# A change to a kernel

A Trainium2 kernel in Tile. Each change is traced through the code before it is run; then its result is given, and at the end why.

## The inputs

From the reference program:

~~~python
D_MODEL = 1024
BATCH = 1
SEQ = 256
DEPTH = 1
SSM_WIDTH = D_MODEL // 2
SSM_GROUP = 16
SSM_GROUPS = SSM_WIDTH // SSM_GROUP
SSM_STATE = 64
DT_MIN = 1e-3
DT_MAX = 1e-1
ATTN_HEADS = 8
HEAD_DIM = 64
ATTN_WIDTH = ATTN_HEADS * HEAD_DIM
MOBA_BLOCK = 256
MOBA_TOPK = 3
Q_CHUNK = 16
D_FF = 4 * D_MODEL
RMS_EPS = 1e-6
NEG_INF = -1e30
IN_COLS = SSM_WIDTH + 3 * ATTN_WIDTH + 2 * D_MODEL
kernel_name = "hybrid_s5_moba_gated_block"
_drawn_inputs = setup_inputs
def setup_inputs(seed: int = 0) -> dict:
    key = jax.random.key(seed)
    ks = jax.random.split(key, 24)
    f32 = jnp.float32
    def nrm(k, shape, scale):
        return jax.random.normal(k, shape, f32) * scale
    def gain(k):
        return 1.0 + 0.01 * jax.random.normal(k, (DEPTH, D_MODEL), f32)
    x = jax.random.normal(ks[0], (BATCH, SEQ, D_MODEL), f32)
    lam_re = -0.5 + 0.01 * jax.random.normal(ks[1], (DEPTH, SSM_GROUPS, SSM_STATE), f32)
    lam_im = (math.pi * jnp.arange(SSM_STATE, dtype=f32))[None, None, :] \
        + 0.01 * jax.random.normal(ks[2], (DEPTH, SSM_GROUPS, SSM_STATE), f32)
    log_dt = jax.random.uniform(ks[3], (DEPTH, SSM_GROUPS), f32,
                                minval=math.log(DT_MIN), maxval=math.log(DT_MAX))
    return {
        "x": x,
        "g_pre_mix": gain(ks[4]),
        "w_in": nrm(ks[5], (DEPTH, D_MODEL, IN_COLS), D_MODEL ** -0.5),
        "lam_re": lam_re,
        "lam_im": lam_im,
        "log_dt": log_dt,
        "b_re": nrm(ks[6], (DEPTH, SSM_GROUPS, SSM_STATE, SSM_GROUP), (2 * SSM_GROUP) ** -0.5),
        "b_im": nrm(ks[7], (DEPTH, SSM_GROUPS, SSM_STATE, SSM_GROUP), (2 * SSM_GROUP) ** -0.5),
        "c_re": nrm(ks[8], (DEPTH, SSM_GROUPS, SSM_GROUP, SSM_STATE), (2 * SSM_STATE) ** -0.5),
        "c_im": nrm(ks[9], (DEPTH, SSM_GROUPS, SSM_GROUP, SSM_STATE), (2 * SSM_STATE) ** -0.5),
        "d_skip": nrm(ks[10], (DEPTH, SSM_WIDTH), 1.0),
        "w_glu": nrm(ks[11], (DEPTH, SSM_WIDTH, SSM_WIDTH), SSM_WIDTH ** -0.5),
        "b_glu": nrm(ks[12], (DEPTH, SSM_WIDTH), 0.01),
        "w_branch_a": nrm(ks[13], (DEPTH, SSM_WIDTH, D_MODEL), SSM_WIDTH ** -0.5),
        "w_branch_b": nrm(ks[14], (DEPTH, ATTN_WIDTH, D_MODEL), ATTN_WIDTH ** -0.5),
        "w_out": nrm(ks[15], (DEPTH, D_MODEL, D_MODEL), D_MODEL ** -0.5),
        "g_post_mix": gain(ks[16]),
        "g_pre_ffn": gain(ks[17]),
        "w_ff1": nrm(ks[18], (DEPTH, D_MODEL, D_FF), D_MODEL ** -0.5),
        "w_ff2": nrm(ks[19], (DEPTH, D_FF, D_MODEL), D_FF ** -0.5),
        "g_post_ffn": gain(ks[20]),
    }
def setup_inputs(seed=0):
    import zlib
    import numpy as np
    out = dict(_drawn_inputs(seed))
    spreads = {}
    factors = {'g_pre_mix': 5.971,
     'lam_re': 200.0,
     'b_glu': 62.422,
     'g_post_mix': 200.0,
     'g_pre_ffn': 200.0,
     'g_post_ffn': 200.0,
     'lam_im': 35.56,
     'log_dt': 40.056,
     'b_re': 50.28,
     'b_im': 50.416,
     'c_re': 50.008,
     'c_im': 49.168}
    for name, (base, spread) in spreads.items():
        noise = np.random.default_rng([zlib.crc32(name.encode()), seed]).standard_normal(out[name].shape)
        drawn = base * np.exp(spread * noise) if base else spread * noise
        out[name] = __import__('jax').numpy.asarray(drawn.astype(out[name].dtype))
    for name, factor in factors.items():
        out[name] = (out[name] * factor).astype(out[name].dtype)
    return out
~~~

## The kernel

This version passes the check below.

~~~python
from contextlib import ExitStack
import numpy as np
import concourse.bass as bass
import concourse.tile as tile
from concourse import mybir
from concourse._compat import with_exitstack
F32 = mybir.dt.float32
F32R = mybir.dt.float32r
I32 = mybir.dt.int32
AF = mybir.ActivationFunctionType
ALU = mybir.AluOpType
AX = mybir.AxisListType
PSUM = bass.MemoryType.PSUM
P = 128
T = 256
D = 1024
KT = D // P
NI = 16
L = 4
NB = T // L
EPS = 1e-6
NEG = -1e30
MAGIC = 12582912.0
TWO_PI = 6.283185307179586
C1 = 6.28125
C2 = 0.0019350051879882812
C3 = 3.019916e-07
C23 = TWO_PI - C1
PI_IN = 3.1415925
HALVES = ((slice(0, 64), slice(0, 16)), (slice(64, 128), slice(16, 32)))
def bcast(t, n):
    return t.unsqueeze(2).to_broadcast([P, t.shape[1], n])
def interleave(*gens):
    gens = list(gens)
    while gens:
        for g in list(gens):
            if next(g, "end") == "end":
                gens.remove(g)
def pair_b(t):
    return t.unsqueeze(1).to_broadcast([P, 2, T])
class Background:
    def __init__(self):
        self.tasks = []
        self.now = 0
    def add(self, gen):
        self.tasks.append([gen, 0])
    def run(self, budget):
        self.now += 1
        for t in list(self.tasks):
            while budget > 0 and t[1] <= self.now:
                c = next(t[0], None)
                if c is None:
                    self.tasks.remove(t)
                    break
                if isinstance(c, tuple):
                    t[1] = self.now + c[1]
                else:
                    budget -= c
    def finish(self, gen):
        for t in list(self.tasks):
            if t[0] is gen:
                for _ in gen:
                    pass
                self.tasks.remove(t)
@with_exitstack
def tile_hybrid_block(ctx, tc, a, out, taps=None):
    nc = tc.nc
    ctx.enter_context(tc.manual_schedule())
    taps = taps or {}
    def tap(name, t):
        if name in taps:
            nc.sync.dma_start(out=taps[name], in_=t)
    const = ctx.enter_context(tc.tile_pool(name="const", bufs=1))
    wts = ctx.enter_context(tc.tile_pool(name="wts", bufs=1))
    small = ctx.enter_context(tc.tile_pool(name="small", bufs=2))
    ps_acc = ctx.enter_context(tc.tile_pool(name="ps_acc", bufs=4, space=PSUM))
    ps_aux = ctx.enter_context(tc.tile_pool(name="ps_aux", bufs=4, space=PSUM))
    def acc():
        t = ps_acc.tile([P, 2, T], F32, name="acc")
        return t
    def aux(shape=(P, 2, T)):
        t = ps_aux.tile(list(shape), F32, name="aux", tag="aux")
        return t
    W_IN = ("ssm", "k", "q", "v", "ga0", "ga1", "gb0", "gb1")
    srcs = {n: a["w_in"][c] for c, n in enumerate(W_IN)}
    srcs.update(glu=a["w_glu"], ba0=a["w_ba"][0], ba1=a["w_ba"][1], bb0=a["w_bb"][0], bb1=a["w_bb"][1],
                wo0=a["w_out"][0], wo1=a["w_out"][1])
    G = 8
    for g in range(G):
        srcs["ff1_%d" % g] = a["w_ff1"][g]
        srcs["ff2_%d" % g] = a["w_ff2"][g]
    order = list(W_IN) + ["bb0", "glu", "bb1", "ba0", "ba1", "wo0", "wo1", "ff1_0"]
    for g in range(1, G):
        order += ["ff1_%d" % g, "ff2_%d" % (g - 1)]
    order.append("ff2_%d" % (G - 1))
    pieces = []
    for n in order:
        flat = srcs[n].rearrange("p k n -> p (k n)")
        pieces += [flat[:, c:c + 1024] for c in range(0, flat.shape[1], 1024)]
    RAW, HL, BUDGET = 3, 5, 1.6
    raws, hls = [], []
    bg = Background()
    state = {"i": 0}
    def load(upto):
        while len(raws) < min(upto, len(pieces)):
            j = len(raws)
            raw = wts.tile([P, 1024], F32, name="w_raw", bufs=RAW)
            raws.append(raw)
            for c in ((0, 512), (512, 1024)) if j == 0 else ((0, 1024),):
                nc.sync.dma_start(out=raw[:, c[0]:c[1]], in_=pieces[j][:, c[0]:c[1]])
    def split_piece(upto):
        while len(hls) < min(upto, len(pieces)):
            j = len(hls)
            load(j + 1)
            hi, lo = hl_tiles()
            nc.scalar.activation(hi, raws[j], AF.Copy)
            nc.vector.tensor_sub(lo, raws[j], hi.bitcast(F32))
            load(j + 1 + RAW)
    def hl_tiles():
        hi = wts.tile([P, 1024], F32R, name="w_hi", bufs=HL)
        lo = wts.tile([P, 1024], F32R, name="w_lo", bufs=HL)
        hls.append((hi, lo))
        return hi, lo
    def split_half(j, h):
        hi, lo = hl_tiles() if h == 0 else hls[j]
        cs = slice(512 * h, 512 * h + 512)
        nc.scalar.activation(hi[:, cs], raws[j][:, cs], AF.Copy)
        nc.vector.tensor_sub(lo[:, cs], raws[j][:, cs], hi[:, cs].bitcast(F32))
    def piece(budget=BUDGET, ahead=3):
        i = state["i"]
        state["i"] += 1
        split_piece(i + 1 + ahead)
        bg.run(budget)
        return hls[i]
    def three(o, wh, wl, xh, xl, start, stop):
        nc.tensor.matmul(o, lhsT=wh, rhs=xh, start=start, stop=False)
        nc.tensor.matmul(o, lhsT=wh, rhs=xl, start=False, stop=False)
        nc.tensor.matmul(o, lhsT=wl, rhs=xh, start=False, stop=stop)
    def chunk(kts, xh, xl, get=acc, budget=BUDGET, tail=False):
        ps = [get(), get()]
        for kp in range(kts // 2):
            hi, lo = piece(budget)
            last = kp == kts // 2 - 1
            km = ([(k2, m) for m in range(4) for k2 in range(2)] if tail and last
                  else [(k2, m) for k2 in range(2) for m in range(4)])
            for k2, m in km:
                kt = 2 * kp + k2
                ws = slice(512 * k2 + P * m, 512 * k2 + P * m + P)
                three(ps[m // 2][:, m % 2, :], hi[:, ws], lo[:, ws], xh[:, kt, :], xl[:, kt, :],
                      start=(kt == 0 and m % 2 == 0), stop=(kt == kts - 1 and m % 2 == 1))
        return ps
    spar = const.tile([P, 3, NI], F32, name="spar")
    cols = const.tile([P, 36], F32, name="cols")
    shp = const.tile([P, 448], F32, name="shp")
    dsk = const.tile([32, NI, 32], F32, name="dsk")
    nc.scalar.dma_start(out=cols, in_=a["cols"])
    nc.scalar.dma_start(out=spar, in_=a["spar"])
    nc.gpsimd.dma_start(out=shp, in_=a["shp"])
    nc.gpsimd.dma_start(out=dsk, in_=a["dskip"])
    g_pre, g_post, g_pre_f, g_post_f = (cols[:, 8 * i:8 * i + 8] for i in range(4))
    b_glu = cols[:, 32:36]
    ident = shp[:, 0:128]
    mask = shp[:, 128:384]
    aidx = shp[:, 384:448]
    ones = const.tile([P, 2], F32, name="ones")
    nc.vector.memset(ones, 1.0)
    mhalf = const.tile([P, 2], F32, name="mhalf")
    nc.vector.memset(mhalf, -0.5)
    half_pi = const.tile([P, 1], F32, name="half_pi")
    nc.vector.memset(half_pi, 1.5707963267948966)
    warm = const.tile([P, 1], F32, name="warm")
    nc.scalar.activation(warm, half_pi, AF.Sin)
    def add_sums(ss, sq, first, last):
        for tt in range(2):
            nc.tensor.matmul(ss[:, tt:tt + 1], lhsT=sq[:, tt * P:(tt + 1) * P], rhs=ones[:, 0:1],
                             start=(first and tt == 0), stop=(last and tt == 1))
    def rstd_col(ss):
        ms = small.tile([P, 2], F32, name="ms")
        nc.vector.tensor_scalar(ms, ss, 1.0 / D, EPS, op0=ALU.mult, op1=ALU.add)
        rc = small.tile([P, 2], F32, name="rc", bufs=1)
        nc.gpsimd.tensor_tensor(rc, ms, mhalf, op=ALU.pow)
        return rc
    def rstd_rows(rc):
        pb = aux()
        for tt in range(2):
            nc.tensor.matmul(pb[:, 0, tt * P:(tt + 1) * P], lhsT=rc[:, tt:tt + 1].to_broadcast([P, P]),
                             rhs=ident, start=(tt == 0), stop=(tt == 1))
        return pb[:, 0, :]
    def split(hi, lo, src):
        nc.scalar.activation(hi, src, AF.Copy)
        nc.vector.tensor_sub(lo, src, hi.bitcast(F32))
    gates = ctx.enter_context(tc.tile_pool(name="gates", bufs=1))
    sg = [gates.tile([P, KT, T], F32, name="sg%d" % i) for i in range(2)]
    phase1 = ExitStack()
    qkv = phase1.enter_context(tc.tile_pool(name="qkv", bufs=1))
    qT = qkv.tile([P, 4, T], F32, name="qT")
    kT = qkv.tile([P, 4, T], F32, name="kT")
    v_tok = qkv.tile([P, 2, 512], F32, name="v_tok")
    u = qkv.tile([P, 4, L, NB], F32, name="u", tag="uv")
    xh = qkv.tile([P, KT, T], F32R, name="xh")
    xl = qkv.tile([P, KT, T], F32R, name="xl")
    att = Attention(nc, phase1.enter_context(tc.tile_pool(name="att", bufs=1)), mask, ident, aux)
    s5_pool = ExitStack()
    sp = s5_pool.enter_context(tc.tile_pool(name="s5", bufs=1))
    s5 = S5(nc, sp, aux, ident, aidx, half_pi, dsk, tap)
    s5.load(a["bc"])
    xT = sp.tile([P, KT, T], F32, name="xT", tag="Tl")
    nc.sync.dma_start(out=xT[:, 0, :], in_=a["x"][:, 0, :])
    load(1)
    nc.sync.dma_start(out=xT[:, 1, :], in_=a["x"][:, 1, :])
    for j in range(1, 4):
        nc.sync.dma_start(out=xT[:, 2 * j:2 * j + 2, :], in_=a["x"][:, 2 * j:2 * j + 2, :])
        load(j + 1 if j < 3 else 3)
    xw = sp.tile([P, 2, 2, T], F32, name="xw", tag="tA")
    xsum = xw[:, 0]
    def x_tile(kt):
        nc.scalar.activation(xh[:, kt, :], xT[:, kt, :], AF.Copy, scale=g_pre[:, kt:kt + 1])
        nc.vector.scalar_tensor_tensor(xl[:, kt, :], in0=xT[:, kt, :], scalar=g_pre[:, kt:kt + 1],
                                       in1=xh[:, kt, :].bitcast(F32), op0=ALU.mult, op1=ALU.subtract)
    def x_square(j):
        sq = xw[:, 1] if j else xsum
        x2 = xT[:, 2 * j:2 * j + 2, :]
        nc.gpsimd.tensor_tensor(sq, x2, x2, op=ALU.mult)
        if j:
            nc.gpsimd.tensor_tensor(xsum, xsum, sq, op=ALU.add)
    x_tile(0)
    split_half(0, 0)
    x_tile(1)
    split_half(0, 1)
    for j in range(4):
        x_square(j)
        s5.zero(j)
        if 0 < j < 3:
            x_tile(2 * j)
            x_tile(2 * j + 1)
            split_piece(j + 1)
        if j == 1:
            s5.exp_dt(spar)
    s5.angles()
    x_tile(6)
    x_tile(7)
    def x_norm():
        yield "lag", 3
        ss = aux((P, 2))
        for m in range(2):
            add_sums(ss, xsum[:, m, :], first=(m == 0), last=(m == 1))
        state["rs_c"] = rstd_col(ss)
        yield 0.1
    rs_b = small.tile([P, T], F32, name="rs_b", tag="rs_b", bufs=1)
    xn_task = x_norm()
    bg.add(xn_task)
    yv = {}
    def s5_first():
        s5.sines()
        yield "lag", 2
        s5.powers()
        yield "lag", 1
        s5.matrices()
        yield from s5.rotation(0)
    first_task = s5_first()
    bg.add(first_task)
    ps = chunk(KT, xh, xl)
    bg.finish(xn_task)
    rs_c = state["rs_c"]
    nc.scalar.activation(rs_b, rstd_rows(rs_c), AF.Copy)
    for m in range(4):
        nc.vector.tensor_tensor(u[:, m].rearrange("p b a -> p a b"),
                                ps[m // 2][:, m % 2, :].rearrange("p (a b) -> p a b", b=L),
                                rs_b.rearrange("p (a b) -> p a b", b=L), op=ALU.mult)
    tap("u", u)
    def s5_rest():
        bg.finish(first_task)
        for q in range(4):
            for be in range(4):
                nc.sync.dma_start(out=s5.U4[32 * be:32 * be + 32, q::4, :],
                                  in_=u[32 * q:32 * q + 32, :, 3 - be, :])
                if be % 2 and q < 2:
                    yield "lag", 1
        yield "lag", 1
        yield from s5.transposes(qkv.tile([P, 2, NI, 32], F32, name="B0", tag="uv"))
        yield from s5.states(0)
        yield from s5.rotation(1)
        yield from s5.local()
        yield from s5.outputs(0)
        yield from s5.states(1)
        yield from s5.outputs(1)
        yv["v"] = v = qkv.tile([P, 4, L, NB], F32, name="v", tag="uv")
        for b in range(4):
            for q in range(4):
                eng = nc.sync if q % 2 else nc.scalar
                eng.dma_start(out=v[32 * q:32 * q + 32, :, b, :], in_=s5.y[32 * b:32 * b + 32, q::4, :])
            yield 1.0
    s5_task = s5_rest()
    bg.add(s5_task)
    def evac(dst, ps):
        for j in range(2):
            nc.vector.tensor_tensor(dst[:, 2 * j:2 * j + 2, :], ps[j], pair_b(rs_b), op=ALU.mult)
    evac(kT, chunk(KT, xh, xl))
    evac(qT, chunk(KT, xh, xl))
    att_task = att.run(qT, kT, v_tok)
    bg.add(att_task)
    pv = [acc(), acc()]
    pvf = [t.rearrange("p a b -> p (a b)") for t in pv]
    for kp in range(4):
        hi, lo = piece()
        for k2 in range(2):
            kt = 2 * kp + k2
            ws = slice(512 * k2, 512 * k2 + 512)
            for tt in range(2):
                ts = slice(tt * P, tt * P + P)
                nc.tensor.matmul(pvf[tt], lhsT=xh[:, kt, ts], rhs=hi[:, ws], start=(kt == 0), stop=False)
                nc.tensor.matmul(pvf[tt], lhsT=xh[:, kt, ts], rhs=lo[:, ws], start=False, stop=False)
                nc.tensor.matmul(pvf[tt], lhsT=xl[:, kt, ts], rhs=hi[:, ws], start=False, stop=(kt == KT - 1))
    for tt in range(2):
        nc.scalar.activation(v_tok[:, tt, :], pvf[tt], AF.Copy, scale=rs_c[:, tt:tt + 1])
    def gate(g, c):
        ps = chunk(KT, xh, xl)
        for j in range(2):
            s = sg[g][:, 4 * c + 2 * j:4 * c + 2 * j + 2, :]
            nc.vector.tensor_tensor(s, ps[j], pair_b(rs_b), op=ALU.mult)
    def sigmoid(g, c):
        for j in range(2):
            s = sg[g][:, 4 * c + 2 * j:4 * c + 2 * j + 2, :]
            nc.scalar.activation(s, s, AF.Sigmoid)
    for g in range(2):
        for c in range(2):
            gate(g, c)
    bg.finish(s5_task)
    bg.finish(att_task)
    s5_pool.close()
    yb_h, yb_l = att.yb_h, att.yb_l
    v = yv["v"]
    tap("vT", v)
    mid = phase1.enter_context(tc.tile_pool(name="mid", bufs=1))
    v_h = mid.tile([P, 4, T], F32R, name="v_h")
    v_l = mid.tile([P, 4, T], F32R, name="v_l")
    ya_h = mid.tile([P, 4, T], F32R, name="ya_h")
    ya_l = mid.tile([P, 4, T], F32R, name="ya_l")
    mg_h = mid.tile([P, KT, T], F32R, name="mg_h")
    mg_l = mid.tile([P, KT, T], F32R, name="mg_l")
    vf = v.rearrange("p m b a -> p m (b a)")
    for j in range(2):
        js = slice(2 * j, 2 * j + 2)
        split(v_h[:, js, :], v_l[:, js, :], vf[:, js, :])
    def branch_b(c):
        pb = chunk(4, yb_h, yb_l)
        for j in range(2):
            s = sg[1][:, 4 * c + 2 * j:4 * c + 2 * j + 2, :]
            nc.vector.tensor_tensor(s, pb[j], s, op=ALU.mult)
    sigmoid(1, 0)
    branch_b(0)
    sigmoid(1, 1)
    ps = chunk(4, v_h, v_l)
    sigmoid(0, 0)
    sigmoid(0, 1)
    for m in range(4):
        sgl = mid.tile([P, L, NB], F32, name="sgl", bufs=2)
        nc.scalar.activation(sgl.rearrange("p b a -> p (b a)"), ps[m // 2][:, m % 2, :], AF.Sigmoid,
                             bias=b_glu[:, m:m + 1])
        nc.vector.tensor_tensor(sgl, sgl, v[:, m], op=ALU.mult)
        split(ya_h[:, m, :].rearrange("p (a b) -> p b a", b=L),
              ya_l[:, m, :].rearrange("p (a b) -> p b a", b=L), sgl)
    branch_b(1)
    for c in range(2):
        pa = chunk(4, ya_h, ya_l)
        for j in range(2):
            ms = slice(4 * c + 2 * j, 4 * c + 2 * j + 2)
            nc.vector.tensor_tensor(sg[0][:, ms, :], pa[j], sg[0][:, ms, :], op=ALU.mult)
            nc.vector.tensor_tensor(sg[0][:, ms, :], sg[0][:, ms, :], sg[1][:, ms, :], op=ALU.add)
            split(mg_h[:, ms, :], mg_l[:, ms, :], sg[0][:, ms, :])
    mix = sg[1]
    msum = small.tile([P, T], F32, name="msum", bufs=1)
    def square_sums(ss, m, src, dst, g, n=8):
        sq = small.tile([P, T], F32, name="sq1", bufs=3)
        nc.scalar.activation(sq, src, AF.Square)
        if dst is not None:
            nc.scalar.activation(dst, src, AF.Copy, scale=g[:, m:m + 1])
        if m == 0:
            nc.gpsimd.tensor_copy(msum, sq)
        elif m < 6:
            nc.gpsimd.tensor_tensor(msum, msum, sq, op=ALU.add)
        else:
            if m == 6:
                add_sums(ss, msum, first=True, last=False)
            add_sums(ss, sq, first=False, last=(m == 7))
    ss = None
    for c in range(2):
        ps = chunk(KT, mg_h, mg_l, tail=(c == 1))
        if c == 1:
            ss = aux((P, 2))
        for m in range(4):
            square_sums(ss, 4 * c + m, ps[m // 2][:, m % 2, :], mix[:, 4 * c + m, :], g_post)
    rm = rstd_rows(rstd_col(ss))
    phase1.close()
    ffn = ctx.enter_context(tc.tile_pool(name="ffn", bufs=1))
    xres = ffn.tile([P, KT, T], F32, name="xres")
    nc.sync.dma_start(out=xres, in_=a["x"])
    hf = ffn.tile([P, KT, T], F32, name="hf")
    h_h = ffn.tile([P, KT, T], F32R, name="h_h")
    h_l = ffn.tile([P, KT, T], F32R, name="h_l")
    for m in range(KT):
        nc.vector.tensor_tensor(mix[:, m, :], mix[:, m, :], rm, op=ALU.mult)
        eng = nc.gpsimd if m % 2 else nc.vector
        eng.tensor_tensor(hf[:, m, :], mix[:, m, :], xres[:, m, :], op=ALU.add)
        nc.scalar.activation(h_h[:, m, :], hf[:, m, :], AF.Copy, scale=g_pre_f[:, m:m + 1])
        nc.vector.scalar_tensor_tensor(h_l[:, m, :], in0=hf[:, m, :], scalar=g_pre_f[:, m:m + 1],
                                       in1=h_h[:, m, :].bitcast(F32), op0=ALU.mult, op1=ALU.subtract)
    po = [acc() for _ in range(4)]
    rh_b = small.tile([P, T], F32, name="rh_b", tag="rs_b", bufs=1)
    def ff1(g):
        ps = chunk(KT, h_h, h_l, get=aux)
        if g == 0:
            ss = aux((P, 2))
            for m in range(KT):
                square_sums(ss, m, hf[:, m, :], None, None)
            nc.scalar.activation(rh_b, rstd_rows(rstd_col(ss)), AF.Copy)
        f_h = ffn.tile([P, 4, T], F32R, name="f_h", bufs=2)
        f_l = ffn.tile([P, 4, T], F32R, name="f_l", bufs=2)
        for j in range(2):
            js = slice(2 * j, 2 * j + 2)
            r = ffn.tile([P, 2, T], F32, name="r", bufs=2)
            nc.vector.scalar_tensor_tensor(r, in0=ps[j], scalar=0.0, in1=pair_b(rh_b),
                                           op0=ALU.max, op1=ALU.mult)
            nc.scalar.activation(f_h[:, js, :], r, AF.Square)
            nc.gpsimd.tensor_tensor(r, r, r, op=ALU.mult)
            nc.vector.tensor_sub(f_l[:, js, :], r, f_h[:, js, :].bitcast(F32))
        return f_h, f_l
    def ff2(g, f_h, f_l):
        last = g == G - 1
        ws = [piece() for _ in range(4)] if last else None
        for k, m in ([(k, m) for m in range(8) for k in range(4)] if last
                     else [(k, m) for k in range(4) for m in range(8)]):
            if not last and m == 0:
                hi, lo = piece()
            elif last:
                hi, lo = ws[k]
            s = slice(P * m, P * m + P)
            three(po[m // 2][:, m % 2, :], hi[:, s], lo[:, s], f_h[:, k, :], f_l[:, k, :],
                  start=(g == 0 and k == 0 and m % 2 == 0), stop=(last and k == 3 and m % 2 == 1))
    prev = None
    for g in range(G):
        cur = ff1(g)
        if prev is not None:
            ff2(g - 1, *prev)
        prev = cur
    ff2(G - 1, *prev)
    fg = sg[0]
    ss = aux((P, 2))
    for m in range(KT):
        square_sums(ss, m, po[m // 2][:, m % 2, :], fg[:, m, :], g_post_f)
    rf = rstd_rows(rstd_col(ss))
    for m in range(KT):
        nc.vector.tensor_tensor(fg[:, m, :], fg[:, m, :], rf, op=ALU.mult)
        eng = nc.gpsimd if m % 2 else nc.vector
        eng.tensor_tensor(fg[:, m, :], fg[:, m, :], hf[:, m, :], op=ALU.add)
        if m % 2:
            nc.sync.dma_start(out=out[:, m - 1:m + 1, :], in_=fg[:, m - 1:m + 1, :])
class S5:
    def __init__(self, nc, sp, aux, ident, aidx, half_pi, dsk, tap):
        self.nc, self.sp, self.aux, self.ident, self.aidx, self.tap = nc, sp, aux, ident, aidx, tap
        self.half_pi, self.dsk = half_pi, dsk
        self.U4 = sp.tile([P, NI, NB], F32, name="U4")
        self.bc = sp.tile([P, 4, NI, 16], F32, name="bc", tag="bcy")
        self.B4 = [sp.tile([P, NI, 4, 32], F32, name="B4%d" % j) for j in range(2)]
        self.CA = [sp.tile([P, NI, 5, 32], F32, name="CA%d" % j) for j in range(2)]
        self.cnt = 0
    def zero(self, part):
        self.nc.gpsimd.memset((self.B4 + self.CA)[part], 0.0)
    def load(self, bc):
        self.nc.gpsimd.dma_start(out=self.bc, in_=bc)
    def sm(self, dt=F32):
        self.cnt += 1
        t = self.sp.tile([P, NI], dt, name="sm%d" % self.cnt)
        return t
    def ts(self, o, i, s1, s2, o0, o1):
        self.nc.vector.tensor_scalar(o, i, s1, s2, op0=o0, op1=o1)
    def tt(self, o, x, y, op, eng=None):
        (eng or self.nc.vector).tensor_tensor(o, x, y, op=op)
    def stt(self, o, x, c, y, o0, o1):
        self.nc.vector.scalar_tensor_tensor(o, in0=x, scalar=c, in1=y, op0=o0, op1=o1)
    def exp(self, o, x):
        sm, ts, tt, stt = self.sm, self.ts, self.tt, self.stt
        xc, n, r, p, h, s1, s2 = sm(), sm(), sm(), sm(), sm(), sm(I32), sm(I32)
        yield ts(xc, x, -104.0, 89.0, ALU.max, ALU.min)
        yield ts(n, xc, 1.4426950408889634, MAGIC, ALU.mult, ALU.add)
        yield ts(n, n, MAGIC, None, ALU.subtract, ALU.bypass)
        yield stt(r, n, -0.693359375, xc, ALU.mult, ALU.add)
        yield ts(h, n, 0.5, MAGIC, ALU.mult, ALU.add)
        yield stt(r, n, 2.12194440e-4, r, ALU.mult, ALU.add)
        yield ts(h, h, MAGIC, None, ALU.subtract, ALU.bypass)
        yield ts(p, r, 1.0 / 5040, None, ALU.mult, ALU.bypass)
        yield tt(n, n, h, ALU.subtract)
        yield stt(p, p, 1.0 / 720, r, ALU.add, ALU.mult)
        yield ts(s1, h, 127.0, 8388608.0, ALU.add, ALU.mult)
        yield stt(p, p, 1.0 / 120, r, ALU.add, ALU.mult)
        yield ts(s2, n, 127.0, 8388608.0, ALU.add, ALU.mult)
        for c in (1.0 / 24, 1.0 / 6, 0.5, 1.0):
            yield stt(p, p, c, r, ALU.add, ALU.mult)
        yield stt(o, p, 1.0, s1.bitcast(F32), ALU.add, ALU.mult)
        yield tt(o, o, s2.bitcast(F32), ALU.mult)
    def exp_dt(self, spar):
        self.lr, self.li, ldt = spar[:, 0, :], spar[:, 1, :], spar[:, 2, :]
        self.den, t0 = self.sm(), self.sm()
        self.dt = self.sm()
        def den():
            yield self.tt(self.den, self.lr, self.lr, ALU.mult)
            yield self.tt(t0, self.li, self.li, ALU.mult)
            yield self.tt(self.den, self.den, t0, ALU.add)
            yield self.nc.vector.reciprocal(self.den, self.den)
        interleave(self.exp(self.dt, ldt), den())
    def angles(self):
        sm, ts, tt, stt = self.sm, self.ts, self.tt, self.stt
        x, th, k, self.ph, self.mag = sm(), sm(), sm(), sm(), sm()
        psi, kk, self.hi, self.lo, self.r4 = sm(), sm(), sm(), sm(), sm()
        ph, hi = self.ph, self.hi
        def reduce():
            yield ts(k, th, 1.0 / TWO_PI, MAGIC, ALU.mult, ALU.add)
            yield ts(k, k, MAGIC, None, ALU.subtract, ALU.bypass)
            yield stt(ph, k, -C1, th, ALU.mult, ALU.add)
            yield stt(ph, k, -C2, ph, ALU.mult, ALU.add)
            yield stt(ph, k, -C3, ph, ALU.mult, ALU.add)
            yield ts(ph, ph, PI_IN, -PI_IN, ALU.min, ALU.max)
            yield ts(kk, ph, 4.0 / TWO_PI, MAGIC, ALU.mult, ALU.add)
            yield ts(kk, kk, MAGIC, None, ALU.subtract, ALU.bypass)
            yield ts(psi, ph, 4.0, None, ALU.mult, ALU.bypass)
            yield stt(psi, kk, -C1, psi, ALU.mult, ALU.add)
            yield stt(psi, kk, -C23, psi, ALU.mult, ALU.add)
            yield ts(hi, psi, 12288.0, None, ALU.add, ALU.bypass)
            yield ts(hi, hi, 12288.0, None, ALU.subtract, ALU.bypass)
            yield tt(self.lo, psi, hi, ALU.subtract)
        tt(th, self.li, self.dt, ALU.mult)
        tt(x, self.lr, self.dt, ALU.mult)
        interleave(reduce(), self.exp(self.mag, x))
        tt(self.r4, self.mag, self.mag, ALU.mult)
        tt(self.r4, self.r4, self.r4, ALU.mult)
    def sines(self):
        nc, sm = self.nc, self.sm
        self.sh, self.ch, ab = sm(), sm(), sm()
        nc.scalar.activation(self.sh, self.ph, AF.Sin, scale=0.5)
        nc.scalar.activation(ab, self.ph, AF.Abs)
        nc.scalar.activation(self.ch, ab, AF.Sin, scale=-0.5, bias=self.half_pi)
    def powers(self):
        sm, ts, tt, stt = self.sm, self.ts, self.tt, self.stt
        self.are = are = self.sp.tile([P, 5, NI], F32, name="are")
        self.aim = aim = self.sp.tile([P, 5, NI], F32, name="aim")
        cs, sn = sm(), sm()
        nr, t0, t1, cre, cim = sm(), sm(), sm(), sm(), sm()
        lr, li, den = self.lr, self.li, self.den
        stt(cs, self.sh, -2.0, self.sh, ALU.mult, ALU.mult)
        stt(sn, self.sh, 2.0, self.ch, ALU.mult, ALU.mult)
        stt(are[:, 1], cs, 1.0, self.mag, ALU.add, ALU.mult)
        tt(aim[:, 1], self.mag, sn, ALU.mult)
        def coef():
            yield ts(nr, are[:, 1], -1.0, None, ALU.add, ALU.bypass)
            yield tt(t1, aim[:, 1], li, ALU.mult)
            yield tt(cre, nr, lr, ALU.mult)
            yield tt(cim, aim[:, 1], lr, ALU.mult)
            yield tt(cre, cre, t1, ALU.add)
            yield tt(t0, nr, li, ALU.mult)
            yield tt(cre, cre, den, ALU.mult)
            yield tt(cim, cim, t0, ALU.subtract)
            yield tt(cim, cim, den, ALU.mult)
        def power(d):
            x0, x1 = d // 2, d - d // 2
            t2, t3, t4, t5 = sm(), sm(), sm(), sm()
            yield tt(t2, are[:, x0], are[:, x1], ALU.mult)
            yield tt(t3, aim[:, x0], aim[:, x1], ALU.mult)
            yield tt(t4, are[:, x0], aim[:, x1], ALU.mult)
            yield tt(t5, aim[:, x0], are[:, x1], ALU.mult)
            yield tt(are[:, d], t2, t3, ALU.subtract)
            yield tt(aim[:, d], t4, t5, ALU.add)
        interleave(coef(), power(2))
        interleave(power(3), power(4))
        self.cre, self.cim = cre, cim
    def matrices(self):
        nc, sp, tt = self.nc, self.sp, self.tt
        G = nc.gpsimd
        are, aim, cre, cim, B4, CA = self.are, self.aim, self.cre, self.cim, self.B4, self.CA
        br, bi, cr, ci = (self.bc[:, j] for j in range(4))
        w1 = sp.tile([P, 4, NI, 16], F32, name="w1", tag="tC")
        bbr, bbi, p0, p1 = (w1[:, j] for j in range(4))
        for d, x, y, op in ((bbr, br, bi, ALU.subtract), (bbi, bi, br, ALU.add)):
            tt(p0, x, bcast(cre, 16), ALU.mult, G)
            tt(p1, y, bcast(cim, 16), ALU.mult, G)
            tt(d, p0, p1, op, G)
        for be in (1, 2, 3):
            for j, x, y, op in ((0, bbr, bbi, ALU.subtract), (1, bbi, bbr, ALU.add)):
                tt(p0, x, bcast(are[:, be], 16), ALU.mult, G)
                tt(p1, y, bcast(aim[:, be], 16), ALU.mult, G)
                for pp, cc in HALVES:
                    tt(B4[j][pp, :, be, cc], p0[pp], p1[pp], op, G)
        nci = ci
        nc.scalar.activation(nci, ci, AF.Copy, scale=-1.0)
        for d in (1, 2, 3, 4):
            for j, x, y, op in ((0, are, aim, ALU.add), (1, aim, are, ALU.subtract)):
                tt(p0, cr, bcast(x[:, d], 16), ALU.mult, G)
                tt(p1, nci, bcast(y[:, d], 16), ALU.mult, G)
                for pp, cc in HALVES:
                    if j:
                        tt(CA[1][pp, :, d, cc], p1[pp], p0[pp], op, G)
                    else:
                        tt(CA[0][pp, :, d, cc], p0[pp], p1[pp], op, G)
        self.first = (bbr, bbi, cr, nci)
    def transposes(self, B0):
        nc, B4, CA = self.nc, self.B4, self.CA
        for t, src in zip((B4[0], B4[1], CA[0], CA[1]), self.first):
            for pp, cc in HALVES:
                nc.scalar.activation(t[pp, :, 0, cc], src[pp], AF.Copy)
        self.B0 = [B0[:, j] for j in range(2)]
        for j in range(2):
            nc.scalar.activation(self.B0[j], B4[j][:, :, 0, :], AF.Copy)
        self.y = self.sp.tile([P, NI, NB], F32, name="y", tag="bcy")
        yield "lag", 1
        self.B4T = B4T = [t.rearrange("p i b c -> p i (b c)") for t in B4]
        for i4 in range(4):
            for j in range(2):
                tp = self.aux((P, 4, P))
                for i in range(4):
                    nc.tensor.transpose(tp[:, i, :], B4T[j][:, 4 * i4 + i, :], self.ident)
                nc.scalar.activation(B4T[j][:, 4 * i4:4 * i4 + 4, :], tp, AF.Copy)
            yield 0.6
        self.tap("B4T0", B4T[0])
    def local(self):
        nc, CA = self.nc, self.CA
        self.Tl = Tl = self.sp.tile([P, NI, 4, 32], F32, name="Tl", tag="Tl")
        nc.gpsimd.memset(Tl, 0.0)
        pt = self.aux((P, 4, P))
        for ct in range(4):
            for j in range(3):
                for q in range(4):
                    ii = 4 * ct + q
                    o = pt[32 * q:32 * q + 32, ct, :]
                    if j < 2:
                        nc.tensor.matmul(o, lhsT=self.B0[j][:, ii, :],
                                         rhs=CA[j][:, ii, 0:4, :].rearrange("p d c -> p (d c)"),
                                         start=(ct == 0 and j == 0), stop=False)
                    else:
                        nc.tensor.matmul(o[:, 0:32], lhsT=self.ident[0:32, 0:32], rhs=self.dsk[:, ii, :],
                                         start=False, stop=(ct == 3))
        yield "lag", 1
        pt4 = pt.rearrange("p t (d c) -> p t d c", c=32)
        for q in range(4):
            for be in range(4):
                nc.scalar.activation(Tl[32 * be:32 * be + 32, q::4, 3 - be:4, :],
                                     pt4[32 * q:32 * q + 32, :, 0:1 + be, :], AF.Copy)
            yield 0.5
    def rotation(self, hf):
        nc, sp, ts = self.nc, self.sp, self.ts
        V, G = nc.vector, nc.gpsimd
        H = NI // 2
        hi, lo, r4 = (t[:, hf * H:hf * H + H] for t in (self.hi, self.lo, self.r4))
        ab3 = self.aidx.unsqueeze(1).to_broadcast([P, H, NB])
        Er, Ei, R = (sp.tile([P, H, NB], F32, name=n) for n in ("Er", "Ei", "R"))
        self.E = Er, Ei, R
        wA = sp.tile([P, 2, H, NB], F32, name="wA", tag="tA")
        wB = sp.tile([P, 2, H, NB], F32, name="wB", tag="tB")
        ang, rnd, alo = wA[:, 0], wA[:, 1], wB[:, 0]
        V.tensor_tensor(alo, ab3, bcast(lo, NB), op=ALU.mult)
        V.tensor_tensor(ang, ab3, bcast(hi, NB), op=ALU.mult)
        yield 1.2
        V.tensor_tensor(rnd, ang, alo, op=ALU.add)
        ts(rnd, rnd, 1.0 / TWO_PI, MAGIC, ALU.mult, ALU.add)
        ts(rnd, rnd, MAGIC, None, ALU.subtract, ALU.bypass)
        yield 1.2
        V.scalar_tensor_tensor(ang, in0=rnd, scalar=-C1, in1=ang, op0=ALU.mult, op1=ALU.add)
        V.scalar_tensor_tensor(ang, in0=rnd, scalar=-C23, in1=ang, op0=ALU.mult, op1=ALU.add)
        yield 1.2
        V.tensor_tensor(ang, ang, alo, op=ALU.add)
        ts(ang, ang, PI_IN, -PI_IN, ALU.min, ALU.max)
        V.memset(R, 0.0)
        V.tensor_copy(R[:, :, 1:], bcast(r4, NB - 1))
        yield "lag", 1
        nc.scalar.activation(Ei, ang, AF.Sin)
        nc.scalar.activation(ang, ang, AF.Abs)
        nc.scalar.activation(Er, ang, AF.Sin, scale=-1.0, bias=self.half_pi)
        yield 0.1
    def states(self, hf):
        nc, sp, aux, U4 = self.nc, self.sp, self.aux, self.U4
        V = nc.vector
        G = nc.gpsimd if hf else nc.vector
        H = NI // 2
        S = [aux((P, H, NB)), aux((P, H, NB))]
        for j in range(2):
            for i in range(H):
                nc.tensor.matmul(S[j][:, i, :], lhsT=self.B4T[j][:, hf * H + i, :], rhs=U4[:, hf * H + i, :],
                                 start=(i == 0), stop=(i == H - 1))
        yield "lag", 1
        er, ei, R = self.E
        wt, pt, zt = (sp.tile([P, 2, H, NB], F32, name="wpz" + n, tag="t" + n) for n in "ABC")
        w, p, z = ([t[:, j] for j in range(2)] for t in (wt, pt, zt))
        V.tensor_tensor(w[0], S[0], er, op=ALU.mult)
        V.tensor_tensor(p[0], S[1], ei, op=ALU.mult)
        G.tensor_tensor(w[0], w[0], p[0], op=ALU.add)
        yield 1.2 if hf else 1.8
        V.tensor_tensor(w[1], S[1], er, op=ALU.mult)
        V.tensor_tensor(p[1], S[0], ei, op=ALU.mult)
        G.tensor_tensor(w[1], w[1], p[1], op=ALU.subtract)
        yield ("lag", 1) if hf else 1.8
        for j in range(2):
            V.tensor_tensor_scan(z[j].rearrange("p i a -> p (i a)"), R.rearrange("p i a -> p (i a)"),
                                 w[j].rearrange("p i a -> p (i a)"), 0.0, op0=ALU.mult, op1=ALU.add)
        yield 1.3
        self.X = X = [sp.tile([P, H, NB + 1], F32, name="X%d" % j) for j in range(2)]
        for j in range(2):
            V.memset(X[j][:, :, 0:1], 0.0)
        V.tensor_tensor(w[0], z[0], er, op=ALU.mult)
        V.tensor_tensor(p[0], z[1], ei, op=ALU.mult)
        G.tensor_tensor(X[0][:, :, 1:], w[0], p[0], op=ALU.subtract)
        yield 1.2 if hf else 1.8
        V.tensor_tensor(w[1], z[1], er, op=ALU.mult)
        V.tensor_tensor(p[1], z[0], ei, op=ALU.mult)
        G.tensor_tensor(X[1][:, :, 1:], w[1], p[1], op=ALU.add)
        yield ("lag", 2) if hf else 1.8
        self.tap("X%d" % hf, X[0])
    def outputs(self, hf):
        nc, CA, U4 = self.nc, self.CA, self.U4
        H = NI // 2
        py = self.aux((P, H, NB))
        for i in range(H):
            ii = hf * H + i
            nc.tensor.matmul(py[:, i, :], lhsT=self.Tl[:, ii].rearrange("p b c -> p (b c)"), rhs=U4[:, ii, :],
                             start=(i == 0), stop=False)
        for i in range(H):
            ii = hf * H + i
            for j in range(2):
                nc.tensor.matmul(py[:, i, :], lhsT=CA[j][:, ii, 1:5, :].rearrange("p d c -> p (d c)"),
                                 rhs=self.X[j][:, i, 0:NB], start=False, stop=(i == H - 1 and j == 1))
        nc.scalar.activation(self.y[:, hf * H:hf * H + H, :], py, AF.Gelu_apprx_tanh)
        yield 0.3
class Attention:
    def __init__(self, nc, pool, mask, ident, aux):
        self.nc, self.pool, self.aux, self.ident = nc, pool, aux, ident
        self.mask = (mask[:, P:2 * P], mask)
        self.prob = [pool.tile([P, 4, n], F32, name="prob%d" % i) for i, n in enumerate((P, T))]
        self.pT0 = pool.tile([P, 4, T], F32, name="pT0")
        self.pT1 = pool.tile([P, 4, P], F32, name="pT1")
        self.mx = [pool.tile([P, 4], F32, name="mx%d" % i) for i in range(2)]
        self.sm = [pool.tile([P, 4], F32, name="sm%d" % i) for i in range(2)]
        self.yb_h = pool.tile([P, 4, T], F32R, name="yb_h")
        self.yb_l = pool.tile([P, 4, T], F32R, name="yb_l")
    def scores(self, g, qt):
        nc, n = self.nc, (P, T)[qt]
        sc = [self.aux((P, 2, n)), self.aux((P, 2, n))]
        for e in range(2):
            for par in range(2):
                rows = slice(64 * par, 64 * par + 64)
                nc.tensor.matmul(sc[par][:, e, :], lhsT=self.qT[rows, 2 * g + e, qt * P:qt * P + P],
                                 rhs=self.kT[rows, 2 * g + e, 0:n], start=(e == 0), stop=(e == 1))
        return sc
    def mask_max(self, qt, sc):
        for h in range(4):
            self.nc.vector.tensor_tensor_reduce(
                out=self.prob[qt][:, h, :], in0=sc[h % 2][:, h // 2, :], in1=self.mask[qt], scale=-0.125,
                scalar=3e38, op0=ALU.add, op1=ALU.min, accum_out=self.mx[qt][:, h:h + 1])
    def exp(self, qt):
        for h in range(4):
            p = self.prob[qt][:, h, :]
            self.nc.scalar.activation(p, p, AF.Exp, scale=-1.0, bias=self.mx[qt][:, h:h + 1],
                                      accum_out=self.sm[qt][:, h:h + 1])
    def norm(self, qt):
        self.nc.vector.reciprocal(self.sm[qt], self.sm[qt])
        for h in range(4):
            p = self.prob[qt][:, h, :]
            self.nc.scalar.activation(p, p, AF.Copy, scale=self.sm[qt][:, h:h + 1])
    def transposes(self):
        nc, (p0, p1) = self.nc, self.prob
        for f in range(2):
            tp = self.aux((P, 2, T))
            for e in range(2):
                h = 2 * f + e
                nc.tensor.transpose(tp[:, e, 0:P], p0[:, h, :], self.ident)
                nc.tensor.transpose(tp[:, e, P:T], p1[:, h, 0:P], self.ident)
            nc.scalar.activation(self.pT0[:, 2 * f:2 * f + 2, :], tp, AF.Copy)
        tp = self.aux((P, 4, P))
        for h in range(4):
            nc.tensor.transpose(tp[:, h, :], p1[:, h, P:T], self.ident)
        nc.scalar.activation(self.pT1, tp, AF.Copy)
    def values(self, g, v_tok):
        nc = self.nc
        yp = self.aux((P, 2, T))
        for e in range(2):
            for kt, pT, qs in ((0, self.pT0, slice(0, T)), (1, self.pT1, slice(P, T))):
                for par in range(2):
                    h = 2 * e + par
                    hc = slice(64 * (4 * g + h), 64 * (4 * g + h) + 64)
                    nc.tensor.matmul(yp[64 * par:64 * par + 64, e, qs], lhsT=v_tok[:, kt, hc], rhs=pT[:, h, :],
                                     start=(e == 0 and kt == 0), stop=(e == 1 and kt == 1))
        gs = slice(2 * g, 2 * g + 2)
        nc.scalar.activation(self.yb_h[:, gs, :], yp, AF.Copy)
        nc.vector.tensor_sub(self.yb_l[:, gs, :], yp, self.yb_h[:, gs, :].bitcast(F32))
    def run(self, qT, kT, v_tok):
        self.qT, self.kT = qT, kT
        yield "lag", 1
        for g in range(2):
            sc = self.scores(g, 0)
            yield "lag", 1
            if g:
                self.values(g - 1, v_tok)
            self.mask_max(0, sc)
            sc = self.scores(g, 1)
            yield "lag", 1
            self.exp(0)
            self.mask_max(1, sc)
            yield "lag", 1
            self.norm(0)
            self.exp(1)
            yield "lag", 1
            self.norm(1)
            yield "lag", 1
            self.transposes()
        yield "lag", 1
        self.values(1, v_tok)
def _layout(i):
    f = {k: np.asarray(v)[0] for k, v in i.items()}
    def kxn(w, n):
        k, c = w.shape
        return np.ascontiguousarray(w.reshape(k // P, P, c // n, n).transpose(2, 1, 0, 3))
    def col(v):
        return v.reshape(-1, P).T
    def states(b):
        return b.reshape(NI, P, *b.shape[2:]).swapaxes(0, 1)
    w_in = kxn(f["w_in"], 512)[[0, 2, 1, 3, 4, 5, 6, 7]]
    ldt = np.repeat(f["log_dt"][:, None], 64, axis=1)
    spar = np.stack([states(f["lam_re"]), states(f["lam_im"]), states(ldt)], axis=1)
    bc = np.stack([states(f["b_re"]), states(f["b_im"]),
                   states(f["c_re"].swapaxes(1, 2)), states(f["c_im"].swapaxes(1, 2))], axis=1)
    dskip = np.zeros((32, NI, 32), np.float32)
    for c in range(32):
        dskip[c, :, c] = f["d_skip"].reshape(NI, 32)[:, c]
    shp = np.zeros((P, 448), np.float32)
    shp[:, 0:128] = np.eye(P)
    shp[:, 256:384] = np.where(np.arange(P)[None, :] <= np.arange(P)[:, None], 0.0, NEG)
    shp[:, 384:448] = np.arange(NB)[None, :]
    return {
        "x": np.ascontiguousarray(f["x"].T.reshape(KT, P, T).swapaxes(0, 1)),
        "cols": np.ascontiguousarray(np.concatenate(
            [col(f[k]) for k in ("g_pre_mix", "g_post_mix", "g_pre_ffn", "g_post_ffn", "b_glu")], axis=1)),
        "shp": shp,
        "spar": np.ascontiguousarray(spar),
        "bc": np.ascontiguousarray(bc),
        "dskip": dskip,
        "w_in": w_in,
        "w_glu": kxn(f["w_glu"], 512)[0],
        "w_ba": kxn(f["w_branch_a"], 512),
        "w_bb": kxn(f["w_branch_b"], 512),
        "w_out": kxn(f["w_out"], 512),
        "w_ff1": kxn(f["w_ff1"], 512),
        "w_ff2": np.ascontiguousarray(f["w_ff2"].reshape(8, 4, P, D).swapaxes(1, 2)),
    }
def kernel(**inputs):
    import concourse.bacc as _bacc
    from concourse.bass_utils import run_bass_kernel_spmd as _run
    arrays = {"in_%s_dram" % k: v for k, v in _layout(inputs).items()}
    nc = _bacc.Bacc("TRN2", target_bir_lowering=False, num_devices=1)
    aps = {k[3:-5]: nc.dram_tensor(k, v.shape, mybir.dt.from_np(v.dtype), kind="ExternalInput").ap()
           for k, v in arrays.items()}
    out = nc.dram_tensor("out_0_dram", (P, KT, T), F32, kind="ExternalOutput").ap()
    with tile.TileContext(nc) as tc:
        tile_hybrid_block(tc, aps, out)
    r = _run(nc, [arrays], core_ids=[0])
    got = np.asarray(r.results[0]["out_0_dram"])
    return np.ascontiguousarray(got.swapaxes(0, 1).reshape(D, T).T)[None]
~~~

## The check

Each version is built for the chip and then run in the instruction-level simulator with its race detector on. The run must end, and the outputs must be finite and agree with the reference within bounds. A version can fail by a data race, a semaphore race, a deadlock, NaN or inf, wrong values, a read of memory that it has not written, or a refusal by the build. The simulator fills memory that was never written with NaN and refuses most reads of bytes that still belong to an earlier tile. Tile gives a tile its slot at its first write; tiles of one tag take their slots in the order in which the code first writes them, while other ready work may be reordered; a deadlock over slots is found when the kernel is built.

## Change 1, to the kernel above

~~~diff
--- before.py
+++ after.py
@@ -47,7 +47,9 @@
     def run(self, budget):
         self.now += 1
         for t in list(self.tasks):
-            while budget > 0 and t[1] <= self.now:
+            first = True
+            while (budget > 0 or first) and t[1] <= self.now:
+                first = False
                 c = next(t[0], None)
                 if c is None:
                     self.tasks.remove(t)
@@ -56,6 +58,8 @@
                     t[1] = self.now + c[1]
                 else:
                     budget -= c
+    def done(self, gen):
+        return all(t[0] is not gen for t in self.tasks)
     def finish(self, gen):
         for t in list(self.tasks):
             if t[0] is gen:
@@ -255,7 +259,7 @@
         yield "lag", 2
         s5.powers()
         yield "lag", 1
-        s5.matrices()
+        yield from s5.matrices(sp.tile([P, 2, NI, 32], F32, name="B0", tag="Tl"))
         yield from s5.rotation(0)
     first_task = s5_first()
     bg.add(first_task)
@@ -269,15 +273,15 @@
                                 rs_b.rearrange("p (a b) -> p a b", b=L), op=ALU.mult)
     tap("u", u)
     def s5_rest():
-        bg.finish(first_task)
         for q in range(4):
             for be in range(4):
                 nc.sync.dma_start(out=s5.U4[32 * be:32 * be + 32, q::4, :],
                                   in_=u[32 * q:32 * q + 32, :, 3 - be, :])
                 if be % 2 and q < 2:
                     yield "lag", 1
-        yield "lag", 1
-        yield from s5.transposes(qkv.tile([P, 2, NI, 32], F32, name="B0", tag="uv"))
+        while not bg.done(first_task):
+            yield "lag", 1
+        yield from s5.transposes()
         yield from s5.states(0)
         yield from s5.rotation(1)
         yield from s5.local()
@@ -572,7 +576,7 @@
         interleave(coef(), power(2))
         interleave(power(3), power(4))
         self.cre, self.cim = cre, cim
-    def matrices(self):
+    def matrices(self, B0):
         nc, sp, tt = self.nc, self.sp, self.tt
         G = nc.gpsimd
         are, aim, cre, cim, B4, CA = self.are, self.aim, self.cre, self.cim, self.B4, self.CA
@@ -583,14 +587,23 @@
             tt(p0, x, bcast(cre, 16), ALU.mult, G)
             tt(p1, y, bcast(cim, 16), ALU.mult, G)
             tt(d, p0, p1, op, G)
+        nci = ci
+        nc.scalar.activation(nci, ci, AF.Copy, scale=-1.0)
+        for pp, cc in HALVES:
+            for j, src in ((0, cr), (1, nci)):
+                nc.scalar.activation(CA[j][pp, :, 0, cc], src[pp], AF.Copy)
+        yield "lag", 2
+        self.B0 = [B0[:, j] for j in range(2)]
+        for j, src in ((0, bbr), (1, bbi)):
+            for pp, cc in HALVES:
+                nc.scalar.activation(B4[j][pp, :, 0, cc], src[pp], AF.Copy)
+            nc.scalar.activation(self.B0[j], B4[j][:, :, 0, :], AF.Copy)
         for be in (1, 2, 3):
             for j, x, y, op in ((0, bbr, bbi, ALU.subtract), (1, bbi, bbr, ALU.add)):
                 tt(p0, x, bcast(are[:, be], 16), ALU.mult, G)
                 tt(p1, y, bcast(aim[:, be], 16), ALU.mult, G)
                 for pp, cc in HALVES:
                     tt(B4[j][pp, :, be, cc], p0[pp], p1[pp], op, G)
-        nci = ci
-        nc.scalar.activation(nci, ci, AF.Copy, scale=-1.0)
         for d in (1, 2, 3, 4):
             for j, x, y, op in ((0, are, aim, ALU.add), (1, aim, are, ALU.subtract)):
                 tt(p0, cr, bcast(x[:, d], 16), ALU.mult, G)
@@ -600,17 +613,9 @@
                         tt(CA[1][pp, :, d, cc], p1[pp], p0[pp], op, G)
                     else:
                         tt(CA[0][pp, :, d, cc], p0[pp], p1[pp], op, G)
-        self.first = (bbr, bbi, cr, nci)
-    def transposes(self, B0):
-        nc, B4, CA = self.nc, self.B4, self.CA
-        for t, src in zip((B4[0], B4[1], CA[0], CA[1]), self.first):
-            for pp, cc in HALVES:
-                nc.scalar.activation(t[pp, :, 0, cc], src[pp], AF.Copy)
-        self.B0 = [B0[:, j] for j in range(2)]
-        for j in range(2):
-            nc.scalar.activation(self.B0[j], B4[j][:, :, 0, :], AF.Copy)
+    def transposes(self):
+        nc, B4 = self.nc, self.B4
         self.y = self.sp.tile([P, NI, NB], F32, name="y", tag="bcy")
-        yield "lag", 1
         self.B4T = B4T = [t.rearrange("p i b c -> p i (b c)") for t in B4]
         for i4 in range(4):
             for j in range(2):
@@ -622,8 +627,6 @@
         self.tap("B4T0", B4T[0])
     def local(self):
         nc, CA = self.nc, self.CA
-        self.Tl = Tl = self.sp.tile([P, NI, 4, 32], F32, name="Tl", tag="Tl")
-        nc.gpsimd.memset(Tl, 0.0)
         pt = self.aux((P, 4, P))
         for ct in range(4):
             for j in range(3):
@@ -637,6 +640,8 @@
                     else:
                         nc.tensor.matmul(o[:, 0:32], lhsT=self.ident[0:32, 0:32], rhs=self.dsk[:, ii, :],
                                          start=False, stop=(ct == 3))
+        self.Tl = Tl = self.sp.tile([P, NI, 4, 32], F32, name="Tl", tag="Tl")
+        nc.vector.memset(Tl, 0.0)
         yield "lag", 1
         pt4 = pt.rearrange("p t (d c) -> p t d c", c=32)
         for q in range(4):
@@ -794,9 +799,9 @@
         for g in range(2):
             sc = self.scores(g, 0)
             yield "lag", 1
+            self.mask_max(0, sc)
             if g:
                 self.values(g - 1, v_tok)
-            self.mask_max(0, sc)
             sc = self.scores(g, 1)
             yield "lag", 1
             self.exp(0)
~~~

### Trace

1. Hunks in order.
   - `Background.run`: a task that is due takes at least one step per run, even with the budget spent.
   - `done` is new.
   - `s5_first` delegates to a generator `matrices`, which gets B0 (`[P,2,16,32]`, 4096 B) under tag "Tl" of `sp` instead of "uv" of `qkv`.
   - `s5_rest` polls `done` instead of calling `bg.finish(first_task)`, and does so after the U4 DMAs.
   - `matrices` negates `ci`, fills the d=0 blocks of CA and B4, and fills B0, with a lag of 2.
   - `transposes` loses those copies.
   - `local` first writes `Tl` after its matmuls, on VectorE.
   - Attention runs `mask_max` before `values`.

2. Timeline of `first_task`, numbering `bg.run` calls. The first chunk is runs 1 to 4.
   - Run 1: sines, due 3. Run 3: powers, due 4.
   - Run 4: `x_norm` comes first in the list (lag 3 from run 1), spends 0.1 and ends. Then `matrices` runs to its yield, due 6.
   - Run 6: the rest of `matrices`, and two rotation steps of 1.2.
   - Run 7: the third rotation step, then a lag.
   - Run 8: the Sin activations, 0.1, then removal.

   Does rotation's `wA` (tag "tA") precede the last read of `xsum`, which is in that tag's earlier tile? `add_sums` is emitted in run 4 and `wA` is first written in run 6, so that order is right.

3. `s5_rest` joins after run 4.
   - Its four lag yields take runs 5 to 8.
   - Run 9 issues the q=2 and q=3 DMAs, then tests `while not bg.done(first_task)`. The task went in run 8, so the loop is not entered.

   Could `finish(s5_task)` spin for ever on that loop? Only with `first_task` alive at run 32. `self.tasks.remove(t)` in run 8 rules that out.

4. Tag "Tl" with one slot: xT, B0, Tl in first-write order.
   - xT's last readers are `x_tile(7)` and `x_square(3)`, emitted before the first chunk. B0's first write is in run 6.
   - B0 is last read by `lhsT=self.B0[j][:, ii, :]` in `local`. `nc.vector.memset(Tl, 0.0)` now follows those matmuls, so it waits on TensorE work emitted earlier.

   With the memset left above the matmuls there would be a cycle; here there is none. The slot stays at 8192 B because xT and Tl already need that. VectorE may memset SBUF fp32.

5. Tag "uv" is now u then v. v is first written by DMA after `outputs(1)`. u's readers are the U4 DMAs, the last emitted in run 9. Tag "bcy": bc is read only inside `matrices`, and y is first written by `outputs(0)`. Tag "tC": w1's readers finish in `matrices`, before `states(0)` writes z.

6. Contents of the d=0 blocks.
   - `zero(j)` memsets B4 and CA for j = 0 to 3 before `angles`, so the moved copies land on zeroed blocks and are not cleared afterwards.
   - `nci` is made by the ScalarE Copy with scale -1 before `((0, cr), (1, nci))` reads it, and GpSimd reads it only later. No earlier line reads `ci`.
   - `bbr` and `bbi` are written by GpSimd before the lag. Later GpSimd writes touch p0 and p1 only.
   - B0 copies `B4[j][:, :, 0, :]` before `transposes` overwrites B4 in place.

   The mapping equals the removed `zip((B4[0], B4[1], CA[0], CA[1]), self.first)`, and no printed line reads `self.first` any more.

7. The removed lag and `finish`: does anything now read CA, B4 or E before it is emitted? `transposes` starts in run 9, after all of `matrices`; `states(0)` uses `self.E` from rotation(0), complete in run 8. Cross-engine order comes from Tile's dependencies.

8. ps_aux has four slots. Both tasks now step in the same run, so the live count needs walking.
   - Runs 9 and 10: each transpose tile is read in its own step. Run 10 opens S0 and S1.
   - Runs 11 and 12: S is read. Live 0.
   - Run 13: scan and X[0]; attention takes its first lag.
   - Run 14: X[1]; `scores(0,0)` opens 2.
   - Run 15: two rotation(1) steps; `mask_max(0)` frees 2, `scores(0,1)` opens 2.
   - Run 16: `mask_max(1)` frees them.
   - Run 17: `local` opens `pt`. Run 18: four 0.5 steps read it.
   - Run 19: py opens and is read; `states(1)` opens S0 and S1 (live 2). Attention runs its transposes, each tile read at once (peak 3), then flows into `scores(1,0)`: live 4, exactly full.
   - Run 20: S0 and S1 are read by the VectorE steps (1.2, then the lag). Attention then runs `mask_max(0)`, freeing 2, `values(0)` takes 1 and frees it, and `scores(1,1)` opens 2.

9. Does the full set in run 19 deadlock? Every read that frees the four tiles is emitted in run 20 ahead of any new aux tile. Those VectorE reads need only work already emitted. A strictly rotating slot choice would make the third transpose tile wait on S0, but S0's readers do not depend on that tile either. Tile takes slots from a free pool in any case.

10. Later runs.
    - Run 21: `mask_max(1)` frees.
    - Run 24: `outputs(1)`, v DMAs for b=0 and 1, and attention's transposes.
    - Run 25: the last v DMAs and `values(1)`.

    Everything ends before `finish` after run 32.

11. Attention reorder. `values(0)` reads pT0, pT1 and v_tok; `mask_max(0)` writes prob[0] and mx[0]. These are disjoint. The transposes of prob[0] were emitted in run 19, so the write follows them. v_tok is written after run 16 and first read in run 20. pT0 is rewritten in run 24, after `values(0)`.

12. Queue order on VectorE: the `Tl` memset in run 17 waits on `local`'s matmuls, which need CA, B0, dsk and one free aux slot. None depends on a later VectorE instruction, so the gate evacuation behind it is only delayed. X0 and X1 are rewritten in run 21, after `outputs(0)` read them in run 19.

13. Weighing. Arithmetic is unchanged and every moved write precedes its read. The riskiest new access is B0 in the "Tl" slot, closed by `Tl` being first written below the `local` matmuls. Second is the full aux pool in run 19, closed by the S reads and the earlier `mask_max`. The forecast is that the version should pass.

Verdict before the run: it passes the check (chance of passing: 86 in 100).

### Result

The version passed the check.

## Why change 1 passed

A near version deadlocked:

~~~text
DeadlockException: Deadlock detected!
Tile w_raw_1336 (needed by I-1337, InstDMACopy from kernel.py::112) is waiting for a slot of tag 'w_raw' (without tag= or offset=, a tile's tag is its name) of pool 'wts' (bufs=3); all of that tag's slots are held by w_raw_1078, w_raw_1167, w_raw_1237.
Tile aux_1283 (needed by I-1284, InstMatmult from kernel.py::789) is waiting for a slot of tag 'aux' (without tag= or offset=, a tile's tag is its name) of pool 'ps_aux' (bufs=4); all of that tag's slots are held by aux_1203, aux_1204, aux_1265, aux_1266.
If the tiles on a line above must be live at the same time, raise bufs= for their tag or give some of them another tag.
[cut]
~~~

From that version to this one:

~~~diff
--- before.py
+++ after.py
@@ -59,4 +59,6 @@
                 else:
                     budget -= c
+    def done(self, gen):
+        return all(t[0] is not gen for t in self.tasks)
     def finish(self, gen):
         for t in list(self.tasks):
@@ -272,5 +274,4 @@
     tap("u", u)
     def s5_rest():
-        bg.finish(first_task)
         for q in range(4):
             for be in range(4):
@@ -279,5 +280,6 @@
                 if be % 2 and q < 2:
                     yield "lag", 1
-        yield "lag", 1
+        while not bg.done(first_task):
+            yield "lag", 1
         yield from s5.transposes()
         yield from s5.states(0)
@@ -798,7 +800,7 @@
             sc = self.scores(g, 0)
             yield "lag", 1
+            self.mask_max(0, sc)
             if g:
                 self.values(g - 1, v_tok)
-            self.mask_max(0, sc)
             sc = self.scores(g, 1)
             yield "lag", 1
~~~

The tightest place is `ps_aux`, with `bufs=4`. In run 19 `states(1)` holds two tiles and `scores(1, 0)` two more, so the pool is full when attention resumes.

In run 20 the S5 task goes first and emits every read of its two tiles. Attention then emits `self.mask_max(0, sc)` before `self.values(g - 1, v_tok)`, so all four tiles have their reads emitted before `values` asks for a tile.

The near version lacked both protections. One more `yield "lag", 1` put S5 one run later (`bg.finish(first_task)`, called in run 5, cost no run), so `states(1)` opened its tiles in run 20, with their reads due in run 21. Attention, holding its scores from run 19, then called `values` ahead of `mask_max`.

The ids fit: aux_1203 and aux_1204 are likely the scores; aux_1265 and aux_1266 likely S, since sixteen matmuls fill 1267 to 1282 before aux_1283, likely `values`. Its slot needed reads placed behind it; the `w_raw` wait likely follows from that stall.

The message gives the rule: a tile waits until a slot of its tag is free. By the counted order either edit alone would avoid this wait (not run). The pass says nothing about the chip.

The trace in hindsight. Step 8 decided it, with step 9: the full pool in run 19 and the reads emitted in run 20. Recounted, those runs hold.

Step 4's "there would be a cycle" does not follow from the printed code: by step 12's own list, the `local` matmuls need nothing that VectorE does after the memset, also with the memset above them.

Step 9 is false in "S0's readers do not depend on that tile either". In run 20 `split_piece` puts a VectorE subtract ahead of the S reads, and that subtract waits for a ScalarE copy queued behind the copy of the third transpose tile. Under a strictly rotating slot choice the S reads would therefore wait on that tile in queue order. The step's last sentence, on the free pool, is what closes the point.

Step 6 is false in "Later GpSimd writes touch p0 and p1 only": the same loops also write `B4` for be 1 to 3 and `CA` for d 1 to 4. `bbr` and `bbi` still stay intact.

Step 12 is false in "X0 and X1 are rewritten in run 21": X[1] gets only its column-0 memset then, and its body in run 22. Both follow `outputs(0)` in run 19.

Step 13 ranked B0 in the "Tl" slot above the aux pool; the near run shows the aux pool was the place that broke. The pass settles the doubts over "Tl", the polling loop and the full pool for the simulator.

To carry over. When a change shifts when interleaved tasks run, or reorders steps inside one, count the live tiles of each shared PSUM tag run by run. At every full point, check that the reads which free a slot are emitted before the next tile of that tag is written.
